# Sliding-window attention block with T5 bias, sinks, gating, residual and norm

A Trainium2 kernel in Tile, and a series of changes to it. Each change is traced through the code, then its result is given.

The kernel handles 4096 tokens in 16 blocks of 256: RMS-normalised projections to Q, K, V and a gate, windowed softmax attention with a T5 bias and sinks, gating, the output projection, the residual and a final norm. The fp32 operands of the projections, the value product and the output product are split into two fp16 halves and multiplied in three PE passes, those of the scores in two; later blocks compute the Q, gate and output products with seven block products in place of eight. Calls are queued by `at` into slots, 25 to a block, and inside a slot into the phases of `PHASES`; `emit` walks slots and phases in that order. SBUF and PSUM tiles come from tags with few buffers (`c` 2, `cc` 2, `mc` 4, `op` 4, `ws` 3, `r` 1), so a first write waits until an older tile of its tag has had its last access.

## The inputs

The reference program's inputs, by name, type and shape:

~~~text
x: float32 [1, 4096, 1024]
t5_table: float32 [32, 16]
norm_g: float32 [1, 1024]
final_g: float32 [1024]
a_w_in: float32 [1, 1024, 2560]
a_sinks: float32 [1, 16]
a_w_out: float32 [1, 1024, 1024]
b_mu: float32 [0, 6, 1024]
b_w_in: float32 [0, 1024, 4096]
b_w0: float32 [0, 1024]
b_w1: float32 [0, 1024, 64]
b_w2: float32 [0, 64, 1024]
b_a0: float32 [0, 1024]
b_a1: float32 [0, 1024, 64]
b_a2: float32 [0, 64, 1024]
b_k_k: float32 [0, 1024]
b_k_a: float32 [0, 1024]
b_r_k: float32 [0, 16, 64]
b_lnx_w: float32 [0, 1024]
b_lnx_b: float32 [0, 1024]
b_w_out: float32 [0, 1024, 1024]
c_w_in: float32 [0, 1024, 3632]
c_cmp_pos_k: float32 [0, 32, 64]
c_cmp_k_w1: float32 [0, 2048, 128]
c_cmp_k_w2: float32 [0, 128, 64]
c_cmp_pos_v: float32 [0, 32, 64]
c_cmp_v_w1: float32 [0, 2048, 128]
c_cmp_v_w2: float32 [0, 128, 64]
c_w_out: float32 [0, 1024, 1024]
d_w_in: float32 [0, 1024, 2560]
d_conv_w: float32 [0, 4, 1280]
d_conv_b: float32 [0, 1280]
d_gate_a_w: float32 [0, 16, 80, 80]
d_gate_a_b: float32 [0, 1280]
d_gate_x_w: float32 [0, 16, 80, 80]
d_gate_x_b: float32 [0, 1280]
d_lambda: float32 [0, 1280]
d_w_out: float32 [0, 1280, 1024]
~~~

## The kernel

This version passes the check below.

~~~python
import math
from contextlib import ExitStack
import numpy as np
import concourse.bass as bass
import concourse.tile as tile
from concourse import mybir
from concourse._compat import with_exitstack
F32 = mybir.dt.float32
F16 = mybir.dt.float16
I32 = mybir.dt.int32
AF = mybir.ActivationFunctionType
OP = mybir.AluOpType
AX = mybir.AxisListType
T = 4096
D = 1024
H = 16
G = 4
HD = 64
P = 128
KC = D // P
TB = 256
NTB = T // TB
WIN = 128
BUCKETS = 32
MAX_DIST = 128
EPS = 1e-6
BIG = 1e34
SX = 2.0 ** 6
SW = 2.0 ** 6
SQ = 2.0 ** 4
SP = 2.0 ** 10
SY = 2.0 ** 2
SO = 2.0 ** 8
PROJ = SX * SW
SCORE = SQ * SQ * math.sqrt(HD)
YS = SY / (SQ * SP * 2.0 * PROJ)
def one_hot_buckets():
    exact = BUCKETS // 2
    hot = np.zeros((BUCKETS, 2 * WIN), np.float32)
    for y in range(2 * WIN):
        d = (WIN - 1 - y) % WIN
        b = d
        if d >= exact:
            b = exact + int(math.log(d / exact) / math.log(MAX_DIST / exact) * (BUCKETS - exact))
            b = min(b, BUCKETS - 1)
        hot[b, y] = 1.0
    return hot
@with_exitstack
def tile_swa_block(ctx, tc, x, xt, t5, norm_g, final_g, w_q, w_kv, w_z, sinks, w_out, hot, out):
    nc = tc.nc
    NQ, NKV = H * HD, G * HD
    const = ctx.enter_context(tc.tile_pool(name="const", bufs=1))
    work = ctx.enter_context(tc.tile_pool(name="work", bufs=1))
    start = ExitStack()
    ramp = start.enter_context(tc.tile_pool(name="ramp", bufs=1))
    pools = {}
    def open_attn():
        start.close()
        pools["attn"] = ctx.enter_context(tc.tile_pool(name="attn", bufs=1, reuse_waits="tile"))
    def atile(shape, dt, tag, bufs):
        return pools["attn"].tile(shape, dt, tag=tag, name=tag, bufs=bufs)
    psum = ctx.enter_context(tc.tile_pool(name="psum", bufs=1, space=bass.MemoryType.PSUM))
    dram = ctx.enter_context(tc.tile_pool(name="dram", bufs=1, space=bass.MemoryType.DRAM))
    def ps(tag, bufs=1, shape=(P, 512), dt=F32):
        return psum.tile(list(shape), dt, tag=tag, name=tag, bufs=bufs)
    gs = const.tile([P, KC], F32, name="gs")
    mhalf = const.tile([P, 1], F32, name="mhalf")
    nc.vector.memset(mhalf, -0.5)
    warm = const.tile([P, 1], F32, name="warm")
    nc.scalar.activation(warm, mhalf, AF.Square)
    xin, xf = {}, {}
    def load_xin(tb):
        xi = work.tile([P, 2, D], F32, tag="xin", name="xin", bufs=1)
        for t in range(2):
            xin[tb, t] = xi[:, t, :]
            r0 = tb * TB + t * P
            nc.sync.dma_start(xin[tb, t], x[r0:r0 + P, :])
    def load_xf(tb):
        for i in range(2):
            xf[tb, i] = work.tile([P, 4, TB], F32, tag="xf", name="xf", bufs=2)
            nc.sync.dma_start(xf[tb, i], xt[tb, :, 4 * i:4 * i + 4, :])
    load_xin(0)
    load_xf(0)
    nc.scalar.dma_start(gs, norm_g.rearrange("(c p) -> p c", p=P))
    ORDER = (("11", "X"), ("s1", "Z"), ("s2", "X"), ("12", "W"), ("s3", "X"), ("s4", "Z"), ("22", "X"))
    LEFT = ("11", "s1", "s2", "12", "s3", "s4", "22")
    RIGHT = ("11", "t1", "t2", "21", "t3", "22", "t4")
    PLAIN = {"q": 2, "z": 3, "o": 3}
    BLOCKS = ("11", "12", "21", "22")
    NRES = 6
    HOME = {"11": 0, "21": 1, "22": 2, "12": 3}
    wq = [const.tile([P, 4, 2, 512], F16, name=f"wq{n}") for n in range(NRES)]
    wkv = const.tile([P, KC, 2, 512], F16, name="wkv")
    wqs = {n: dram.tile([P, 4, 2, 512], F16, name=f"wqs{n}") for n in range(NRES, 7)}
    wzs = {n: dram.tile([P, 4, 2, 512], F16, name=f"wzs{n}") for n in set(LEFT) | set(BLOCKS)}
    wos = {n: dram.tile([P, 4, 2, 512], F16, name=f"wos{n}") for n in set(RIGHT) | set(BLOCKS)}
    def split(hi, lo, f, scale):
        nc.scalar.activation(hi, f, AF.Copy, scale=scale)
        nc.vector.scalar_tensor_tensor(lo, f, scale, hi, op0=OP.mult, op1=OP.subtract)
    def load_kv(kc):
        st = work.tile([P, 512], F32, tag=("q00", "q01", "q10", "q11", "z00", "z01", "z10", "z11")[kc], name="wst",
                       bufs=1)
        nc.sync.dma_start(st, w_kv[kc * P:(kc + 1) * P, :])
        return st
    def load_pair(w, c, st):
        for j in range(2):
            nc.sync.dma_start(st[:, j, :], w[(4 * j + c) * P:(4 * j + c + 1) * P, :])
        return st
    def factor(name, left, st):
        def blk(i, j):
            return st[:, j - 1, (i - 1) * 512:i * 512] if left else st[:, i - 1, (j - 1) * 512:j * 512]
        if name[0] not in "st":
            return blk(int(name[0]), int(name[1]))
        dst, l, r, op = {"s1": ((2, 1), (2, 1), (2, 2), OP.add), "s2": ((2, 1), (2, 1), (1, 1), OP.subtract),
                         "s3": ((1, 1), (2, 2), (2, 1), OP.subtract), "s4": ((1, 2), (1, 2), (2, 1), OP.subtract),
                         "t1": ((1, 2), (1, 2), (1, 1), OP.subtract), "t2": ((1, 2), (2, 2), (1, 2), OP.subtract),
                         "t3": ((1, 1), (1, 2), (1, 1), OP.subtract), "t4": ((2, 1), (2, 1), (1, 2), OP.subtract)}[name]
        nc.gpsimd.tensor_tensor(blk(*dst), blk(*l), blk(*r), op=op)
        return blk(*dst)
    def g_of(name, left, c):
        return gs[:, 4 * int(name[1]) - 4 + c:4 * int(name[1]) - 3 + c] if left else SO
    def to_dram(where, c, f, scale):
        w = work.tile([P, 2, 512], F16, tag="op", name="wsp", bufs=4)
        split(w[:, 0], w[:, 1], f, scale)
        nc.scalar.dma_start(where[:, c], w)
    def plain_q(name, c, st):
        w = wq[HOME[name]]
        split(w[:, c, 0], w[:, c, 1], factor(name, True, st), g_of(name, True, c))
    def plain_z(name, raw):
        w = work.tile([P, 4, 2, 512], F16, tag="ws", name="ws", bufs=3)
        for c in range(4):
            split(w[:, c, 0], w[:, c, 1], factor(name, True, raw[c]), g_of(name, True, c))
        WS["z", name] = w
        nc.scalar.dma_start(wzs[name], w)
    def plain_o(c):
        st = load_pair(w_out, c, atile([P, 2, D], F32, "r", 1))
        for name in BLOCKS:
            to_dram(wos[name], c, factor(name, False, st), SO)
    def sums(w, c, left, to):
        st = work.tile([P, 2, D], F32, tag="xin", name="wst", bufs=1)
        load_pair(w, c, st)
        if left:
            for j in range(2):
                nc.scalar.activation(st[:, j, :], st[:, j, :], AF.Copy, scale=gs[:, 4 * j + c:4 * j + c + 1])
        for n, name in enumerate(LEFT if left else RIGHT):
            if name[0] in "st":
                to(n, name, c, factor(name, left, st))
    def sum_q(n, name, c, f):
        split(wq[n][:, c, 0], wq[n][:, c, 1], f, 1.0)
    def sum_z(n, name, c, f):
        to_dram(wzs[name], c, f, 1.0)
    def sum_o(n, name, c, f):
        to_dram(wos[name], c, f, SO)
    ji = const.tile([P, P], I32, name="ji")
    nc.gpsimd.iota(ji, pattern=[[1, P]], base=0, channel_multiplier=-1)
    ident = const.tile([P, P], F32, name="ident")
    nc.vector.tensor_scalar(ident, ji, 0.0, None, op0=OP.is_equal)
    own_m = const.tile([P, P], F16, name="own_m")
    nc.vector.tensor_scalar(own_m, ji, 0.0, None, op0=OP.is_ge)
    ij = const.tile([P, HD], I32, name="ij")
    for a in range(2):
        nc.gpsimd.iota(ij[a * HD:(a + 1) * HD], pattern=[[-1, HD]], base=0, channel_multiplier=1)
    sel = const.tile([P, HD], I32, name="sel")
    nc.vector.tensor_scalar(sel, ij, 0.0, None, op0=OP.is_ge)
    pre = const.tile([P, 2, P], F32, name="pre")
    nc.vector.memset(pre[:, 0, HD:], -BIG)
    nc.vector.memset(pre[:, 1, :HD], 0.0)
    for r in range(2):
        nc.vector.tensor_scalar(pre[:, r, r * HD:(r + 1) * HD], ij, 0.0, -BIG, op0=OP.is_lt, op1=OP.mult)
    nc.vector.tensor_scalar(gs, gs, SW, None, op0=OP.mult)
    xs = {}
    sq = {}
    def x_square(tb, t):
        sq[tb, t] = work.tile([P, 1], F32, tag="rs", name="rs", bufs=2)
        nc.scalar.activation(xin[tb, t], xin[tb, t], AF.Square, accum_out=sq[tb, t])
    def power(s, scale, eps, tag):
        ms = work.tile([P, 1], F32, tag=tag + "ms", name="ms", bufs=2)
        nc.vector.tensor_scalar(ms, s, scale, eps, op0=OP.mult, op1=OP.add)
        rr = work.tile([P, 1], F32, tag=tag + "rr", name="rr", bufs=2)
        nc.gpsimd.tensor_tensor(rr, ms, mhalf, op=OP.pow)
        return rr
    def x_factor(tb):
        for t in range(2):
            xs[tb, t] = power(sq.pop((tb, t)), 1.0 / (D * SX * SX), EPS / (SX * SX), "x")
    rows = {}
    def x_row(tb):
        p = ps("tp", 2)[:, 0:TB]
        for t in range(2):
            nc.tensor.transpose(p[:, t * P:(t + 1) * P], xs[tb, t].to_broadcast([P, P]), ident)
        rows[tb] = p
    def x_scale(tb, i):
        f = xf[tb, i]
        nc.vector.tensor_tensor(f, f, rows[tb][:, None, :].to_broadcast([P, 4, TB]), op=OP.mult)
    XB, XS = {}, {}
    def x_split(tb, i):
        d = work.tile([P, 4, 2, TB], F16, tag=f"xb{i}", name="xb", bufs=1)
        nc.scalar.activation(d[:, :, 0, :], xf[tb, i], AF.Copy)
        nc.vector.tensor_tensor(d[:, :, 1, :], xf[tb, i], d[:, :, 0, :], op=OP.subtract)
        XB[tb, i] = d
    def x_blk(tb, i, j):
        return xf[tb, i - 1][:, :, (j - 1) * P:j * P]
    SUM = {"t1": ((1, 2), (1, 2), (1, 1)), "t2": ((1, 2), (2, 2), (1, 2)),
           "t3": ((1, 1), (1, 2), (1, 1)), "t4": ((2, 1), (2, 1), (1, 2))}
    def x_sum(tb, n):
        dst, l, r = (x_blk(tb, *b) for b in SUM[n])
        nc.gpsimd.tensor_tensor(dst, l, r, op=OP.subtract)
    def x_sum_split(tb, n):
        s = x_blk(tb, *SUM[n][0])
        d = work.tile([P, 4, 2, P], F16, tag=f"x{n}", name="xs", bufs=1)
        nc.scalar.activation(d[:, :, 0, :], s, AF.Copy)
        nc.vector.tensor_tensor(d[:, :, 1, :], s, d[:, :, 0, :], op=OP.subtract)
        XS[tb, n] = d
    PASSES = ((0, 0), (0, 1), (1, 0))
    def right_x(tb, name, kc, xi):
        if name[0] == "t":
            return XS[tb, name][:, kc, xi, :]
        i, t = int(name[0]) - 1, int(name[1]) - 1
        return XB[tb, i][:, kc, xi, t * P:(t + 1) * P]
    WS = {}
    def load_s(key, name, src):
        WS[key, name] = work.tile([P, 4, 2, 512], F16, tag="ws", name="ws", bufs=3)
        nc.sync.dma_start(WS[key, name], src)
    def stream(key, name):
        return lambda kc, wi: WS[key, name][:, kc, wi, :]
    def left_q(name):
        n = LEFT.index(name)
        return (lambda kc, wi: wq[n][:, kc, wi, :]) if n < NRES else stream("q", name)
    def left_q_plain(name):
        return lambda kc, wi: wq[HOME[name]][:, kc, wi, :]
    def left_z(name):
        return stream("z", name)
    def product_t(tb, left, right, p, place, fresh):
        for c in range(4):
            k = 0
            for kc in range(4):
                for wi, xi in PASSES:
                    nc.tensor.matmul(place(p, c), left(kc, wi)[:, c * P:(c + 1) * P], right_x(tb, right, kc, xi),
                                     start=fresh and c == 0 and k == 0, stop=c == 3 and k == 11,
                                     skip_group_check=not fresh)
                    k += 1
    def place_q(p, c):
        return p.rearrange("p (b s c i) -> p b c s i", b=2, s=2, c=2)[:, c // 2, c % 2]
    def place_z(p, c):
        return p[:, c * P:(c + 1) * P]
    def xx(tb, xi, kc):
        return XB[tb, kc // 4][:, kc % 4, xi, :]
    def proj_k(tb, gp, p):
        k = 0
        for kc in range(KC):
            for wi, xi in PASSES:
                nc.tensor.matmul(p[:, gp * TB:(gp + 1) * TB], wkv[:, kc, wi, gp * P:(gp + 1) * P], xx(tb, xi, kc),
                                 start=k == 0, stop=k == 23)
                k += 1
    Q, V, Z = {}, {}, {}
    K = const.tile([P, 2, 2, 2, P + TB], F16, name="K")
    nc.vector.memset(K[:, :, :, :, TB:], 0.0)
    def copy_m(p, scale):
        m = work.tile([P, 512], F32, tag="mc", name="mc", bufs=4)
        nc.scalar.activation(m, p, AF.Copy, scale=scale)
        return m
    def add_m(p, m):
        c = work.tile([P, 512], F32, tag="cc", name="cc", bufs=2)
        nc.vector.tensor_tensor(c, p, m, op=OP.add)
        return c
    def add_mm(a, b):
        c = work.tile([P, 512], F32, tag="cc", name="cc", bufs=2)
        nc.gpsimd.tensor_tensor(c, a, b, op=OP.add)
        return c
    def done_q(tb, gp, t, f):
        q = work.tile([P, 2, 512], F16, tag=f"q{gp}{t}", name="q", bufs=1)
        for e in range(2):
            own, other = slice(e * HD, (e + 1) * HD), slice((1 - e) * HD, (2 - e) * HD)
            nc.scalar.activation(q[own, e], f[own], AF.Copy, scale=SQ / PROJ)
            nc.vector.scalar_tensor_tensor(q[other, e], f[own], SQ / PROJ, q[own, e], op0=OP.mult, op1=OP.subtract)
        Q[tb, gp, t] = q
    def evac_k(tb, p, e):
        if e == 0:
            nc.vector.tensor_copy(K[:, :, :, :, 0:P], K[:, :, :, :, TB:])
        pv = p.rearrange("p (g t) -> p g t", g=2)
        own, other = slice(e * HD, (e + 1) * HD), slice((1 - e) * HD, (2 - e) * HD)
        hi, lo = (K[own, e, hl, :, P:] for hl in range(2))
        nc.scalar.activation(hi, pv[own], AF.Copy, scale=SQ / PROJ)
        nc.vector.scalar_tensor_tensor(lo, pv[own], SQ / PROJ, hi, op0=OP.mult, op1=OP.subtract)
        nc.scalar.activation(K[other, e, 0, :, P:], pv[own], AF.Copy, scale=SQ / PROJ)
        nc.vector.tensor_copy(K[other, e, 1, :, P:], lo)
    def proj_v(tb, t, p):
        k = 0
        for kc in range(KC):
            for wi, xi in PASSES:
                nc.tensor.matmul(p[:, t * TB:(t + 1) * TB], xx(tb, xi, kc)[:, t * P:(t + 1) * P],
                                 wkv[:, kc, wi, NKV:], start=k == 0, stop=k == 23)
                k += 1
    VF, DV = {}, {}
    DF = {}
    def evac_v(tb, p):
        v = work.tile([P, 2, 2, NKV], F16, tag="v", name="v", bufs=2)
        V[tb] = v
        pv = p.rearrange("p (t f) -> p t f", t=2)
        f = work.tile([P, 2, NKV], F32, tag="vf", name="vf", bufs=2)
        VF[tb] = f
        nc.scalar.activation(f, pv, AF.Copy, scale=SQ / PROJ)
        nc.scalar.activation(v[:, :, 0, :], pv, AF.Copy, scale=SQ / PROJ)
        nc.vector.scalar_tensor_tensor(v[:, :, 1, :], pv, SQ / PROJ, v[:, :, 0, :], op0=OP.mult, op1=OP.subtract)
    def diff_v(tb):
        f = VF[tb]
        d = work.tile([P, 2, NKV], F32, tag="mc", name="df", bufs=4)
        if tb:
            nc.gpsimd.tensor_tensor(d[:, 0], f[:, 0], VF[tb - 1][:, 1], op=OP.subtract)
        else:
            nc.gpsimd.tensor_copy(d[:, 0], f[:, 0])
        nc.gpsimd.tensor_tensor(d[:, 1], f[:, 1], f[:, 0], op=OP.subtract)
        DF[tb] = d
    def split_dv(tb):
        d = DF.pop(tb)
        dv = work.tile([P, 2, 2, NKV], F16, tag="dv", name="dv", bufs=2)
        DV[tb] = dv
        nc.scalar.activation(dv[:, :, 0, :], d, AF.Copy)
        nc.vector.tensor_tensor(dv[:, :, 1, :], d, dv[:, :, 0, :], op=OP.subtract)
    def done_z(tb, gp, t, f):
        z = work.tile([P, 512], F32, tag=f"z{gp}{t}", name="z", bufs=1)
        nc.scalar.activation(z, f, AF.Tanh, scale=0.5 / PROJ)
        nc.vector.scalar_tensor_tensor(z, z, 1.0, f, op0=OP.add, op1=OP.mult)
        Z[tb, gp, t] = z
    bias = const.tile([P, H // 2, HD + P], F32, name="bias")
    sink = const.tile([P, G, 2, 2], F32, name="sink")
    gf = const.tile([P, D], F32, name="gf")
    def make_bias():
        th = const.tile([BUCKETS, H], F32, name="th")
        nc.sync.dma_start(th, t5)
        hb = work.tile([BUCKETS, 2 * WIN], F32, tag="mc", name="hb", bufs=4)
        nc.sync.dma_start(hb, hot)
        s1 = const.tile([P, H], F32, name="s1")
        nc.sync.dma_start(s1, bass.AP(tensor=sinks.tensor, offset=sinks.offset, ap=[[0, P], [1, H]]))
        pe = ps("tp", 2)
        nc.tensor.matmul(pe[:H, :2 * WIN], th, hb, start=True, stop=True)
        row = work.tile([H, 2 * WIN], F32, tag="cc", name="row", bufs=2)
        nc.vector.tensor_scalar(row, pe[:H, :2 * WIN], SCORE, None, op0=OP.mult)
        scr = dram.tile([H, HD, 2 * WIN], F32, name="scr")
        nc.sync.dma_start(scr, row[:, None, :].to_broadcast([H, HD, 2 * WIN]))
        for e in range(2):
            src = bass.AP(tensor=scr.tensor, offset=scr.offset + e * HD * 2 * WIN + HD - 1,
                          ap=[[2 * WIN - 1, HD], [2 * HD * 2 * WIN, H // 2], [1, HD + P]])
            nc.sync.dma_start(bias[e * HD:(e + 1) * HD], src)
        nc.sync.dma_start(gf, bass.AP(tensor=final_g.tensor, offset=final_g.offset, ap=[[0, P], [1, D]]))
        s4 = s1.rearrange("p (g c e) -> p g c e", g=G, c=2)
        for e in range(2):
            for r in range(2):
                nc.vector.tensor_scalar(sink[e * HD:(e + 1) * HD, :, r, :], s4[e * HD:(e + 1) * HD, :, :, e], -1.0,
                                        None, op0=OP.mult)
    class Pair:
        def __init__(self, tb, gp, t):
            self.tb, self.gp, self.t = tb, gp, t
            self.first = tb == 0 and t == 0
            self.s, self.pt, self.pm, self.c = {}, {}, {}, None
        def scores(self, e):
            for r in range(2):
                self.half(e, r)
        def half(self, e, r):
            q = Q[self.tb, self.gp, self.t]
            s = ps("s", 2, (P, 2, 256))
            for hp in range(2):
                lhs = q[:, e, (2 * hp + r) * P:(2 * hp + r + 1) * P]
                for hl in range(2):
                    k = K[:, e, hl, self.gp]
                    if r == 0:
                        rhs = k[:, self.t * P:self.t * P + 3 * HD]
                    else:
                        a = k[:, self.t * P + 3 * HD:self.t * P + 4 * HD]
                        rhs = bass.AP(tensor=a.tensor, offset=a.offset, ap=[a.ap[0], [-HD, 3], [1, HD]])
                    nc.tensor.matmul(s[:, hp, 0:3 * HD], lhs, rhs, start=hl == 0, stop=hl == 1)
            self.s[e, r] = s
        def post(self, e):
            g = 2 * self.gp + e
            if not self.c:
                self.c = atile([P, 8, P + 1], F32, "c", 2)
                self.m = work.tile([P, 8], F32, tag="m", name="m", bufs=3)
                self.l = work.tile([P, 8], F32, tag="l", name="l", bufs=3)
                sk = sink[:, 2 * self.gp:2 * self.gp + 2].rearrange("p g r c -> p (g r c)")
                nc.gpsimd.tensor_copy(self.c[:, :, P], sk)
            for r in range(2):
                s = self.s.pop((e, r))
                dst, src = s[:, :, 0:HD], s[:, :, 2 * HD:3 * HD]
                if r:
                    dst, src = src, dst
                nc.vector.copy_predicated(dst, sel[:, None, :].to_broadcast([P, 2, HD]), src)
                for hp in range(2):
                    u = 4 * e + 2 * r + hp
                    b = bias[:, 2 * g + hp, (1 - r) * HD:(1 - r) * HD + P]
                    sv = s[:, hp, r * HD:r * HD + P]
                    cu = self.c[:, u, :P]
                    if self.first:
                        nc.vector.tensor_tensor(cu, sv, b, op=OP.add)
                        sv, b = cu, pre[:, r, :]
                    nc.vector.tensor_tensor_reduce(out=cu, in0=sv, in1=b, scale=-1.0 / SCORE,
                                                   scalar=sink[:, g, r, hp:hp + 1], op0=OP.add, op1=OP.min,
                                                   accum_out=self.m[:, u:u + 1])
        def exps(self, e):
            for u in range(4 * e, 4 * e + 4):
                cu = self.c[:, u, :]
                nc.scalar.activation(cu, cu, AF.Exp, bias=self.m[:, u:u + 1], scale=-1.0,
                                     accum_out=self.l[:, u:u + 1])
        def normalise(self, e):
            rl = work.tile([P, 4], F32, tag="rl", name="rl", bufs=3)
            nc.vector.reciprocal(rl, self.l[:, 4 * e:4 * e + 4])
            for u in range(4):
                cu = self.c[:, 4 * e + u, :P]
                if u % 2:
                    nc.scalar.activation(cu, cu, AF.Copy, scale=rl[:, u:u + 1])
                else:
                    nc.vector.tensor_scalar(cu, cu, rl[:, u:u + 1], None, op0=OP.mult)
        def turn(self, e):
            p = ps("tp", 2)
            pv = p.rearrange("p (h q) -> p h q", h=4)
            for u in range(4):
                r, hp = divmod(u, 2)
                nc.tensor.transpose(pv[:, 2 * hp:2 * hp + 2, r * HD:(r + 1) * HD], self.c[:, 4 * e + u, :P], ident)
            w = atile([P, 2, 512], F16, f"pt{e}", 1)
            nc.scalar.activation(w[:, 0], p, AF.Copy, scale=SP)
            nc.vector.scalar_tensor_tensor(w[:, 1], p, SP, w[:, 0], op0=OP.mult, op1=OP.subtract)
            self.pt[e] = w
            self.pm[e] = atile([P, 2, 512], F16, f"pm{e}", 1)
            nc.vector.tensor_tensor(self.pm[e].rearrange("p l (h q) -> p (l h) q", h=4),
                                    w.rearrange("p l (h q) -> p (l h) q", h=4),
                                    own_m[:, None, :].to_broadcast([P, 8, P]), op=OP.mult)
        def values(self):
            o = ps("o")
            tb, t = self.tb, self.t
            if self.first:
                todo = [(self.pm, V[tb], 0)]
            else:
                todo = [(self.pt, V[tb] if t else V[tb - 1], 1 - t), (self.pm, DV[tb], t)]
            n = 3 * len(todo)
            k = 0
            for w, v, vt in todo:
                for vi, pi in PASSES:
                    for e in range(2):
                        g = 2 * self.gp + e
                        nc.tensor.matmul(o[e * HD:(e + 1) * HD, :], v[:, vt, vi, g * HD:(g + 1) * HD], w[e][:, pi],
                                         start=k == 0, stop=k == n - 1)
                    k += 1
            self.o = o
        def gate(self):
            y = atile([P, 512], F32, f"y{self.gp}{self.t}", 1)
            nc.vector.scalar_tensor_tensor(y, self.o, YS, Z[self.tb, self.gp, self.t], op0=OP.mult, op1=OP.mult)
            Y[self.tb, self.t, self.gp] = y
    Y = {}
    R = {}
    def load_r(tb):
        r = atile([P, 2, D], F32, "r", 1)
        for t in range(2):
            R[tb, t] = r[:, t, :]
            r0 = tb * TB + t * P
            nc.sync.dma_start(R[tb, t], x[r0:r0 + P, :])
    YO = {}
    YSUM = {"s1": ((1, 0), (1, 0), (1, 1), OP.add), "s2": ((1, 0), (1, 0), (0, 0), OP.subtract),
            "s4": ((0, 1), (0, 1), (1, 0), OP.subtract), "s3": ((1, 0), (1, 1), (1, 0), OP.subtract)}
    def sum_y(tb, name):
        dst, l, r, op = YSUM[name]
        nc.gpsimd.tensor_tensor(Y[(tb, *dst)], Y[(tb, *l)], Y[(tb, *r)], op=op)
    def split_y(tb, name):
        s = Y[(tb, *YSUM[name][0])] if name in YSUM else Y[tb, int(name[0]) - 1, int(name[1]) - 1]
        YO[name] = work.tile([P, 2, 512], F16, tag="op", name="yo", bufs=4)
        nc.scalar.activation(YO[name][:, 0], s, AF.Copy)
        nc.vector.tensor_tensor(YO[name][:, 1], s, YO[name][:, 0], op=OP.subtract)
    def product_o(left, right, p, fresh):
        k = 0
        for c in range(4):
            for wi, yi in PASSES:
                nc.tensor.matmul(p, YO[left][:, yi, c * P:(c + 1) * P], right(c, wi), start=fresh and k == 0,
                                 stop=k == 11, skip_group_check=not fresh)
                k += 1
    def res(tb, t, eh):
        return R[tb, t][:, eh * 512:(eh + 1) * 512]
    CS = 1.0 / (SY * SO)
    def add_p(tb, t, eh, p):
        r = res(tb, t, eh)
        nc.vector.scalar_tensor_tensor(r, p, CS, r, op0=OP.mult, op1=OP.add)
    def add_c(tb, t, eh, m):
        r = res(tb, t, eh)
        nc.gpsimd.tensor_tensor(r, r, m, op=OP.add)
    def out_square(tb, t):
        junk = work.tile([P, D], F16, tag="op", name="junk", bufs=4)
        sq["o", tb, t] = work.tile([P, 1], F32, tag="ss", name="ss", bufs=2)
        nc.scalar.activation(junk, R[tb, t], AF.Square, accum_out=sq["o", tb, t])
    def out_factor(tb, t):
        R[tb, t, "rr"] = power(sq.pop(("o", tb, t)), 1.0 / D, EPS, "o")
    def out_store(tb, t):
        r = R[tb, t]
        nc.vector.scalar_tensor_tensor(r, r, R[tb, t, "rr"], gf, op0=OP.mult, op1=OP.mult)
        r0 = tb * TB + t * P
        nc.sync.dma_start(out[r0:r0 + P, :], r)
    SLOTS = 25
    total = SLOTS * (NTB + 1) + 30
    PHASES = ("bank", "attn", "sum", "split", "soft", "load", "main", "scores")
    work_of = [{n: [] for n in PHASES} for _ in range(total)]
    def at(phase, s, f, *a):
        work_of[s][phase].append(lambda: f(*a))
    banks = {}
    def bank(key, name):
        banks[key] = ps(f"p{name}")
        return banks[key]
    def filler(slots, key, name, f, evac):
        at("main", slots[0], lambda: f(0, bank(key, name)))
        at("main", slots[1], lambda: f(1, banks[key]))
        for i, e in enumerate(evac):
            at("bank", slots[1] + 1 + i, lambda e=e: e(banks[key]))
    def chain(slots, key, names, f, steps):
        def go(n):
            b = "XZW".index(ORDER[n][1])
            p = bank((key, b), names[b]) if n in (0, 1, 3) else banks[key, b]
            f(n, p)
        for n, s in enumerate(slots):
            at("main", s, go, n)
            at("bank", s + 1, lambda n=n: steps[n](banks[key, "XZW".index(ORDER[n][1])]))
    def chain_t(S, tb, key, names, left, place, done):
        keep = {}
        k = key
        def copy(name):
            return lambda p: keep.update({name: copy_m(p, 1.0)})
        def add(name, m):
            return lambda p: keep.update({name: add_m(p, keep[m])})
        steps = [copy("m1"), copy("m5"), copy("u2"), add("11", "m1"), copy("u3"), add("12", "u2"),
                 lambda p: done(tb, 1, 0, p)]
        chain(S[k], (key, tb), names,
              lambda n, p: product_t(tb, left(LEFT[n]), RIGHT[n], p, place, n in (0, 1, 3)), steps)
        at("sum", S[k + "p22"], lambda: keep.update({"22": add_mm(keep["u3"], keep["m5"])}))
        for gp, t in ((0, 0), (0, 1), (1, 1)):
            at("split", S[f"{k}s{gp + 1}{t + 1}"], lambda gp=gp, t=t: done(tb, gp, t, keep[f"{gp + 1}{t + 1}"]))
    def plain(slots, key, names, f, done):
        for b, (i, j) in enumerate(((1, 1), (1, 2), (2, 1), (2, 2))):
            def go(k, b=b, i=i, j=j):
                if k == 1:
                    bank((key, b), names[b])
                f(i, j, k, banks[key, b], k == 1)
            for k in (1, 2):
                at("main", slots[2 * b + k - 1], go, k)
            at("bank", slots[2 * b + 1] + 1, lambda b=b, i=i, j=j: done(i - 1, j - 1, banks[key, b]))
    def plain_t(slots, tb, key, names, left, place, done):
        plain(slots, (key, tb), names,
              lambda i, j, k, p, fresh: product_t(tb, left(f"{i}{k}"), f"{k}{j}", p, place, fresh),
              lambda gp, t, p: done(tb, gp, t, p))
    STEADY = {
        "q": (0, 1, 3, 5, 6, 4, 9), "k": (7, 8), "v": (10, 12), "z": (11, 13, 14, 15, 17, 16, 20),
        "o": (43, 44, 46, 48, 49, 47, 52),
        "qplain": (0, 1, 2, 3, 4, 5, 6, 6), "zplain": (11, 13, 14, 15, 16, 17, 20, 20),
        "oplain": (43, 44, 46, 47, 48, 49, 50, 50),
        "qp22": 12, "qs11": 7, "qs12": 12, "qs22": 13, "vd": 14, "dv": 19,
        "zp22": 20, "zs11": 17, "zs12": 29, "zs22": 29,
        "op": (49, 47, 52, 53), "on": (53, 55), "om": (54, 57), "os": (55, 58), "res": 40,
        "ysum": {"s1": 40, "s2": 43, "s4": 44, "s3": 46},
        "ysplit": {"11": 40, "s1": 41, "12": 43, "s2": 44, "s4": 45, "s3": 47, "22": 49},
        "yplain": {"11": 40, "12": 41, "21": 44, "22": 45},
        "pairs": {(0, 0): (11, 12, 14, 15, 20, 13, 14, 17, 20, 22, 24, 25),
                  (1, 0): (17, 18, 21, 26, 28, 20, 21, 23, 24, 26, 30, 31),
                  (0, 1): (22, 23, 25, 30, 33, 24, 25, 27, 29, 32, 35, 38),
                  (1, 1): (26, 27, 31, 34, 36, 30, 31, 33, 34, 36, 38, 39)},
        "xload": 5, "xq": (11, 12), "xm": 13, "xr": 14, "xscale": (15, 17), "xsplit": (16, 19),
        "xsum": {"t1": 17, "t2": 23, "t3": 25, "t4": 26}, "xsumsplit": {"t1": 22, "t2": 24, "t3": 26, "t4": 28},
    }
    SHORT = (0, 1, 2, 3, 5, 2, 3, 4, 5, 7, 8, 9)
    def moved(pairs, by):
        return {p: tuple(s + d for s in v) for (p, v), d in zip(pairs.items(), by)}
    FIRST = dict(STEADY, k=(0, 1), v=(2, 3), qplain=(4, 5, 6, 7, 8, 9, 10, 10), vd=5, dv=6,
                 zplain=(11, 12, 13, 14, 15, 16, 17, 17), xload=8, pairs=moved(STEADY["pairs"], (7, 5, 4, 2)))
    LAST = dict(STEADY, vd=13, dv=15, zs12=18, zp22=19, zs22=20,
                pairs={p: tuple(s + d for d in SHORT) for p, s in zip(STEADY["pairs"], (11, 14, 17, 20))},
                o=(31, 32, 33, 35, 36, 34, 37), op=(34, 35, 35, 37), on=(37, 38), om=(37, 38), os=(38, 39), res=33,
                ysum={"s1": 30, "s2": 31, "s4": 32, "s3": 33},
                ysplit={"11": 29, "s1": 30, "12": 31, "s2": 31, "s4": 32, "s3": 34, "22": 34})
    def block(tb):
        s0 = SLOTS * tb
        plan = {0: FIRST, NTB - 1: LAST}.get(tb, STEADY)
        def there(v):
            if isinstance(v, dict):
                return {k: there(a) for k, a in v.items()}
            return tuple(s0 + s for s in v) if isinstance(v, tuple) else s0 + v
        S = {k: there(v) for k, v in plan.items()}
        isplain = {n: tb < m for n, m in PLAIN.items()}
        if isplain["q"]:
            plain_t(S["qplain"], tb, "q", "cabc" if tb == 0 else "abca", left_q_plain, place_q, done_q)
        else:
            for n in range(NRES, 7):
                at("load", S["q"][n] - 4, load_s, "q", LEFT[n], wqs[n])
            chain_t(S, tb, "q", "abc", left_q, place_q, done_q)
        filler(S["k"], ("k", tb), "a" if tb == 0 else "b", lambda a, p: proj_k(tb, a, p),
               [lambda p, e=e: evac_k(tb, p, e) for e in range(2)])
        filler(S["v"], ("v", tb), "b" if tb == 0 else "c", lambda a, p: proj_v(tb, a, p), [lambda p: evac_v(tb, p)])
        at("sum", S["vd"], diff_v, tb)
        at("split", S["dv"], split_dv, tb)
        if isplain["z"]:
            slots = S["zplain"]
            for b, s in zip(BLOCKS, (slots[0] - 4, slots[0] - 3, slots[4] - 4, slots[5] - 4)):
                if tb:
                    at("load", s, load_s, "z", b, wzs[b])
            plain_t(slots, tb, "z", "abca" if tb == 0 else "baba", left_z, place_z, done_z)
        else:
            for n, s in enumerate(S["z"]):
                at("load", s - 4, load_s, "z", LEFT[n], wzs[LEFT[n]])
            chain_t(S, tb, "z", "bac", left_z, place_z, done_z)
        for (gp, t), (sc0, po0, ex0, no0, tu0, sc1, po1, ex1, no1, tu1, va, ga) in S["pairs"].items():
            pr = Pair(tb, gp, t)
            for e, (sc, po, ex, no, tu) in enumerate(((sc0, po0, ex0, no0, tu0), (sc1, po1, ex1, no1, tu1))):
                at("scores", sc, pr.scores, e)
                at("attn", po, pr.post, e)
                at("soft", ex, pr.exps, e)
                at("soft", no, pr.normalise, e)
                at("attn", tu, pr.turn, e)
            at("attn", va, pr.values)
            at("attn", ga, pr.gate)
        if isplain["o"]:
            slots = S["oplain"]
            for n, (b, s) in enumerate(zip(("11", "21", "12", "22") * 2, slots)):
                at("load", s - 4, load_s, ("o", n), b, wos[b])
            for b, s in S["yplain"].items():
                at("split", s, split_y, tb, b)
            plain(slots, ("o", tb), "cbac" if tb + 1 < PLAIN["z"] else "cabc",
                  lambda i, j, k, p, fresh: product_o(f"{i}{k}", stream(("o", 4 * i + 2 * j + k - 7), f"{k}{j}"), p,
                                                      fresh),
                  lambda t, eh, p: add_p(tb, t, eh, p))
        else:
            for n, s in enumerate(S["o"]):
                at("load", s - 4, load_s, "o", RIGHT[n], wos[RIGHT[n]])
            for n, s in S["ysum"].items():
                at("sum", s, sum_y, tb, n)
            for n, s in S["ysplit"].items():
                at("split", s, split_y, tb, n)
            keep = {}
            def copy(name):
                return lambda p: keep.update({name: copy_m(p, CS)})
            steps = [copy(0), copy(1), copy(2), lambda p: add_p(tb, 0, 0, p), copy(3), lambda p: add_p(tb, 0, 1, p),
                     lambda p: add_p(tb, 1, 0, p)]
            chain(S["o"], ("o", tb), "cab", lambda n, p: product_o(LEFT[n], stream("o", RIGHT[n]), p, n in (0, 1, 3)),
                  steps)
            for i, (t, eh) in enumerate(((0, 0), (1, 1), (0, 1), (1, 1))):
                at("sum", S["op"][i], lambda i=i, t=t, eh=eh: add_c(tb, t, eh, keep[i]))
        at("load", S["res"], load_r, tb)
        for t in range(2):
            at("soft", S["on"][t], out_square, tb, t)
            at("soft", S["om"][t], out_factor, tb, t)
            at("split", S["os"][t], out_store, tb, t)
        if tb + 1 < NTB:
            at("load", S["xload"], load_xin, tb + 1)
            at("load", S["xload"], load_xf, tb + 1)
            for t in range(2):
                at("soft", S["xq"][t], x_square, tb + 1, t)
            at("soft", S["xm"], x_factor, tb + 1)
            at("attn", S["xr"], x_row, tb + 1)
            for i in range(2):
                at("split", S["xscale"][i], x_scale, tb + 1, i)
                at("split", S["xsplit"][i], x_split, tb + 1, i)
            if tb + 1 >= min(PLAIN["q"], PLAIN["z"]):
                for n in SUM:
                    at("sum", S["xsum"][n], x_sum, tb + 1, n)
                    at("split", S["xsumsplit"][n], x_sum_split, tb + 1, n)
    for tb in range(NTB):
        block(tb)
    for t in range(2):
        x_square(0, t)
    x_factor(0)
    x_row(0)
    for i in range(2):
        x_scale(0, i)
    kv = [load_kv(kc) for kc in range(KC)]
    raw = {}
    for c in range(4):
        st = (work.tile([P, 2, D], F32, tag="ws", name="wst", bufs=3) if c < 3 else
              ramp.tile([P, 2, D], F32, tag="raw3", name="wst", bufs=1))
        raw["q", c] = load_pair(w_q, c, st)
    for c in range(3):
        raw["z", c] = load_pair(w_z, c, ramp.tile([P, 2, D], F32, tag=f"raw{c}", name="wst", bufs=1))
    for i in range(2):
        x_split(0, i)
        for kc in range(4 * i, 4 * i + 4):
            split(wkv[:, kc, 0], wkv[:, kc, 1], kv[kc], gs[:, kc:kc + 1])
    for name in BLOCKS:
        for c in range(4):
            plain_q(name, c, raw["q", c])
    raw["z", 3] = load_pair(w_z, 3, ramp.tile([P, 2, D], F32, tag="raw3", name="wst", bufs=1))
    for n, name in enumerate(BLOCKS):
        at("split", (6, 7, 9, 11)[n], lambda name=name: plain_z(name, [raw["z", c] for c in range(4)]))
    at("load", 8, make_bias)
    work_of[18]["bank"].insert(0, open_attn)
    at("load", 12, lambda: nc.sync.dma_start(wqs[6], wq[HOME["22"]]))
    for c in range(4):
        at("split", (18, 22, 25, 28)[c], plain_o, c)
        at("soft", SLOTS + (13, 17, 21, 25)[c], sums, w_q, c, True, sum_q)
        at("soft", 2 * SLOTS + (13, 17, 21, 25)[c], sums, w_z, c, True, sum_z)
        at("soft", 3 * SLOTS + (13, 17, 21, 25)[c], sums, w_out, c, False, sum_o)
    def emit(slots):
        for s in slots:
            for n in PHASES:
                for f in work_of[s][n]:
                    f()
    emit(range(total))
def kernel(**inputs):
    import concourse.bacc as bacc
    from concourse.bass_utils import run_bass_kernel_spmd
    nc = bacc.Bacc("TRN2", target_bir_lowering=False, num_devices=1, dynamic_dma_scratch_size=1024)
    arrays, args = {}, []
    def give(name, a):
        a = np.ascontiguousarray(a)
        arrays[name] = a
        args.append(nc.dram_tensor(name, a.shape, mybir.dt.from_np(a.dtype), kind="ExternalInput").ap())
    def rows(a):
        return np.asarray(a, np.float32)
    x = rows(inputs["x"]).reshape(T, D)
    w = rows(inputs["a_w_in"]).reshape(D, -1)
    nq, nkv = H * HD, G * HD
    def heads(a):
        return a.reshape(D, 2, 2, H // G, HD).transpose(0, 1, 3, 2, 4).reshape(D, nq)
    give("in_x", x)
    give("in_xt", x.reshape(NTB, TB, KC, P).transpose(0, 3, 2, 1))
    for n in ("t5_table", "norm_g", "final_g"):
        give(f"in_{n}", rows(inputs[n]).reshape(-1) if n != "t5_table" else rows(inputs[n]))
    give("in_wq", heads(w[:, :nq]))
    give("in_wkv", w[:, nq:nq + 2 * nkv])
    give("in_wz", heads(w[:, nq + 2 * nkv:]))
    give("in_a_sinks", rows(inputs["a_sinks"]).reshape(H))
    give("in_wo", rows(inputs["a_w_out"]).reshape(2, 2, H // G, HD, D).transpose(0, 2, 1, 3, 4).reshape(nq, D))
    give("in_hot", one_hot_buckets())
    args.append(nc.dram_tensor("out_0", (T, D), F32, kind="ExternalOutput").ap())
    with tile.TileContext(nc, schedule_with_timeline_sim=True) as tc:
        tile_swa_block(tc, *args)
    r = run_bass_kernel_spmd(nc, [arrays], core_ids=[0])
    return np.asarray(r.results[0]["out_0"]).reshape(1, T, D)
~~~

## The check

Each version is built for the chip and then run in the instruction-level simulator with its race detector on. The run must end, and the outputs must be finite and agree with the reference within bounds. A version can fail by a data race (a PSUM bank conflict among them), a semaphore race, a deadlock, NaN or inf, wrong values, a read of memory that it has not written, or a refusal by the build. The simulator fills memory that was never written with NaN and refuses most reads of bytes that still belong to an earlier tile. Tile gives a tile its slot at its first write; tiles of one tag take their slots in the order in which the code first writes them, while other ready work may be reordered; a deadlock over slots is found when the kernel is built.

## Change 1, to the kernel above

~~~diff
--- before.py
+++ after.py
@@ -88,6 +88,7 @@
     PLAIN = {"q": 2, "z": 3, "o": 3}
     BLOCKS = ("11", "12", "21", "22")
     NRES = 6
+    STATIC = 75
     HOME = {"11": 0, "21": 1, "22": 2, "12": 3}
     wq = [const.tile([P, 4, 2, 512], F16, name=f"wq{n}") for n in range(NRES)]
     wkv = const.tile([P, KC, 2, 512], F16, name="wkv")
@@ -691,7 +692,10 @@
             for n in PHASES:
                 for f in work_of[s][n]:
                     f()
-    emit(range(total))
+    emit(range(STATIC))
+    with tc.manual_schedule(engines={mybir.EngineType.PE, mybir.EngineType.Activation, mybir.EngineType.DVE,
+                                     mybir.EngineType.Pool}):
+        emit(range(STATIC, total))
 def kernel(**inputs):
     import concourse.bacc as bacc
     from concourse.bass_utils import run_bass_kernel_spmd
~~~

From slot 75 on, PE, Activation, DVE and Pool work is emitted inside `tc.manual_schedule`, while earlier slots stay with the scheduler. Two things are to be checked: whether every `c` tile that `Pair.post` first writes waits only on `turn` calls that PE can reach in code order, and whether the `op` tiles shared by `split_y` and `sum_o` are freed without waiting on work queued behind them.

Pool's `nc.gpsimd.tensor_copy(self.c[:, :, P], sk)` first writes a `c` tile, PE's transposes in `turn` read it last, and there are two buffers. `STEADY` posts at slots 12, 18, 23 and 27, with last turns at 22, 28, 33 and 36. The first three posts need turns at 8, 11 and 22, earlier in code. Slot 27 needs `turn(0)` of pair (1, 0) at 28. Its `normalise` is at 26, and between that `post` and that turn PE holds at most the previous block's last output product, which uses a split of 24 and a bank copied at 25, so nothing behind that `post` is needed. In `LAST`, slots 18 and 21 emit the turn before the post.

`sum_o` writes four `op` tiles at each of slots 88, 92, 96 and 100. Block 2's `split_y` calls at 90, 91, 94 and 95 hold all four buffers, so Activation waits at 96. `YO["11"]` is last read by PE's product at 96, whose bank was emptied at 92; PE needs nothing behind Activation's wait. Each `sum_o` tile then leaves by `nc.scalar.dma_start(where[:, c], w)`, issued before the next tile's split.

Verdict: it passes the check.

Result: the version passed the check.

## Change 2, to the kernel above

This one passes the check and is taken as given; a later change starts from it.

~~~diff
--- before.py
+++ after.py
@@ -88,6 +88,7 @@
     PLAIN = {"q": 2, "z": 3, "o": 3}
     BLOCKS = ("11", "12", "21", "22")
     NRES = 6
+    STATIC = 0
     HOME = {"11": 0, "21": 1, "22": 2, "12": 3}
     wq = [const.tile([P, 4, 2, 512], F16, name=f"wq{n}") for n in range(NRES)]
     wkv = const.tile([P, KC, 2, 512], F16, name="wkv")
@@ -643,7 +644,7 @@
             at("load", S["xload"], load_xf, tb + 1)
             for t in range(2):
                 at("soft", S["xq"][t], x_square, tb + 1, t)
-            at("soft", S["xm"], x_factor, tb + 1)
+            at("attn", S["xm"], x_factor, tb + 1)
             at("attn", S["xr"], x_row, tb + 1)
             for i in range(2):
                 at("split", S["xscale"][i], x_scale, tb + 1, i)
@@ -692,6 +693,9 @@
                 for f in work_of[s][n]:
                     f()
     emit(range(total))
+    with tc.manual_schedule(engines={mybir.EngineType.PE, mybir.EngineType.Activation, mybir.EngineType.DVE,
+                                     mybir.EngineType.Pool}):
+        pass
 def kernel(**inputs):
     import concourse.bacc as bacc
     from concourse.bass_utils import run_bass_kernel_spmd
~~~

## Change 3, on top of change 2

~~~diff
--- before.py
+++ after.py
@@ -274,16 +274,18 @@
             nc.scalar.activation(q[own, e], f[own], AF.Copy, scale=SQ / PROJ)
             nc.vector.scalar_tensor_tensor(q[other, e], f[own], SQ / PROJ, q[own, e], op0=OP.mult, op1=OP.subtract)
         Q[tb, gp, t] = q
-    def evac_k(tb, p, e):
-        if e == 0:
-            nc.vector.tensor_copy(K[:, :, :, :, 0:P], K[:, :, :, :, TB:])
+    def evac_k(tb, p):
+        nc.vector.tensor_copy(K[:, :, :, :, 0:P], K[:, :, :, :, TB:])
         pv = p.rearrange("p (g t) -> p g t", g=2)
-        own, other = slice(e * HD, (e + 1) * HD), slice((1 - e) * HD, (2 - e) * HD)
-        hi, lo = (K[own, e, hl, :, P:] for hl in range(2))
-        nc.scalar.activation(hi, pv[own], AF.Copy, scale=SQ / PROJ)
-        nc.vector.scalar_tensor_tensor(lo, pv[own], SQ / PROJ, hi, op0=OP.mult, op1=OP.subtract)
-        nc.scalar.activation(K[other, e, 0, :, P:], pv[own], AF.Copy, scale=SQ / PROJ)
-        nc.vector.tensor_copy(K[other, e, 1, :, P:], lo)
+        half = [slice(e * HD, (e + 1) * HD) for e in range(2)]
+        for e in range(2):
+            hi, lo = (K[half[e], e, hl, :, P:] for hl in range(2))
+            nc.scalar.activation(hi, pv[half[e]], AF.Copy, scale=SQ / PROJ)
+            nc.vector.scalar_tensor_tensor(lo, pv[half[e]], SQ / PROJ, hi, op0=OP.mult, op1=OP.subtract)
+        for e in range(2):
+            other = half[1 - e]
+            nc.scalar.activation(K[other, e, 0, :, P:], pv[half[e]], AF.Copy, scale=SQ / PROJ)
+            nc.vector.tensor_copy(K[other, e, 1, :, P:], K[half[e], e, 1, :, P:])
     def proj_v(tb, t, p):
         k = 0
         for kc in range(KC):
@@ -503,8 +505,7 @@
     def filler(slots, key, name, f, evac):
         at("main", slots[0], lambda: f(0, bank(key, name)))
         at("main", slots[1], lambda: f(1, banks[key]))
-        for i, e in enumerate(evac):
-            at("bank", slots[1] + 1 + i, lambda e=e: e(banks[key]))
+        at("bank", slots[1] + 1, lambda: evac(banks[key]))
     def chain(slots, key, names, f, steps):
         def go(n):
             b = "XZW".index(ORDER[n][1])
@@ -545,18 +546,19 @@
         "o": (43, 44, 46, 48, 49, 47, 52),
         "qplain": (0, 1, 2, 3, 4, 5, 6, 6), "zplain": (11, 13, 14, 15, 16, 17, 20, 20),
         "oplain": (43, 44, 46, 47, 48, 49, 50, 50),
-        "qp22": 12, "qs11": 7, "qs12": 12, "qs22": 13, "vd": 14, "dv": 19,
-        "zp22": 20, "zs11": 17, "zs12": 29, "zs22": 29,
-        "op": (49, 47, 52, 53), "on": (53, 55), "om": (54, 57), "os": (55, 58), "res": 40,
-        "ysum": {"s1": 40, "s2": 43, "s4": 44, "s3": 46},
-        "ysplit": {"11": 40, "s1": 41, "12": 43, "s2": 44, "s4": 45, "s3": 47, "22": 49},
+        "qp22": 9, "qs11": 7, "qs12": 6, "qs22": 15, "vd": 14, "dv": 18,
+        "zp22": 20, "zs11": 18, "zs12": 29, "zs22": 26,
+        "op": (50, 48, 49, 55), "on": (52, 56), "om": (54, 58), "os": (58, 61), "res": 40,
+        "ysum": {"s1": 41, "s2": 43, "s4": 44, "s3": 46},
+        "ysplit": {"11": 40, "s1": 42, "12": 41, "s2": 44, "s4": 45, "s3": 47, "22": 49},
         "yplain": {"11": 40, "12": 41, "21": 44, "22": 45},
-        "pairs": {(0, 0): (11, 12, 14, 15, 20, 13, 14, 17, 20, 22, 24, 25),
-                  (1, 0): (17, 18, 21, 26, 28, 20, 21, 23, 24, 26, 30, 31),
-                  (0, 1): (22, 23, 25, 30, 33, 24, 25, 27, 29, 32, 35, 38),
-                  (1, 1): (26, 27, 31, 34, 36, 30, 31, 33, 34, 36, 38, 39)},
-        "xload": 5, "xq": (11, 12), "xm": 13, "xr": 14, "xscale": (15, 17), "xsplit": (16, 19),
-        "xsum": {"t1": 17, "t2": 23, "t3": 25, "t4": 26}, "xsumsplit": {"t1": 22, "t2": 24, "t3": 26, "t4": 28},
+        "pairs": {(0, 0): (10, 11, 14, 20, 22, 12, 13, 17, 18, 20, 25, 27),
+                  (1, 0): (16, 17, 21, 22, 27, 18, 21, 23, 24, 26, 29, 31),
+                  (0, 1): (22, 23, 25, 26, 33, 24, 25, 28, 29, 32, 36, 38),
+                  (1, 1): (26, 28, 30, 35, 37, 29, 30, 33, 35, 37, 39, 40)},
+        "xload": 5, "xq": (11, 11), "xm": 12, "xr": 13, "xscale": (14, 14), "xsplit": (16, 19),
+        "xsum": {"t1": 17, "t2": 22, "t3": 26, "t4": 27},
+        "xsumsplit": {"t1": 19, "t2": 24, "t3": 29, "t4": 28},
     }
     SHORT = (0, 1, 2, 3, 5, 2, 3, 4, 5, 7, 8, 9)
     def moved(pairs, by):
@@ -565,12 +567,13 @@
                  zplain=(11, 12, 13, 14, 15, 16, 17, 17), xload=8, pairs=moved(STEADY["pairs"], (7, 5, 4, 2)))
     LAST = dict(STEADY, vd=13, dv=15, zs12=18, zp22=19, zs22=20,
                 pairs={p: tuple(s + d for d in SHORT) for p, s in zip(STEADY["pairs"], (11, 14, 17, 20))},
-                o=(31, 32, 33, 35, 36, 34, 37), op=(34, 35, 35, 37), on=(37, 38), om=(37, 38), os=(38, 39), res=33,
+                o=(31, 32, 33, 35, 36, 34, 37), op=(34, 35, 35, 37), on=(37, 38), om=(38, 39), os=(38, 39), res=32,
                 ysum={"s1": 30, "s2": 31, "s4": 32, "s3": 33},
                 ysplit={"11": 29, "s1": 30, "12": 31, "s2": 31, "s4": 32, "s3": 34, "22": 34})
+    NEXT_TO_LAST = dict(STEADY, op=(49, 48, 47, 51), on=(50, 54), om=(51, 55), os=(52, 56))
     def block(tb):
         s0 = SLOTS * tb
-        plan = {0: FIRST, NTB - 1: LAST}.get(tb, STEADY)
+        plan = {0: FIRST, NTB - 2: NEXT_TO_LAST, NTB - 1: LAST}.get(tb, STEADY)
         def there(v):
             if isinstance(v, dict):
                 return {k: there(a) for k, a in v.items()}
@@ -584,8 +587,8 @@
                 at("load", S["q"][n] - 4, load_s, "q", LEFT[n], wqs[n])
             chain_t(S, tb, "q", "abc", left_q, place_q, done_q)
         filler(S["k"], ("k", tb), "a" if tb == 0 else "b", lambda a, p: proj_k(tb, a, p),
-               [lambda p, e=e: evac_k(tb, p, e) for e in range(2)])
-        filler(S["v"], ("v", tb), "b" if tb == 0 else "c", lambda a, p: proj_v(tb, a, p), [lambda p: evac_v(tb, p)])
+               lambda p: evac_k(tb, p))
+        filler(S["v"], ("v", tb), "b" if tb == 0 else "c", lambda a, p: proj_v(tb, a, p), lambda p: evac_v(tb, p))
         at("sum", S["vd"], diff_v, tb)
         at("split", S["dv"], split_dv, tb)
         if isplain["z"]:
@@ -637,7 +640,7 @@
         at("load", S["res"], load_r, tb)
         for t in range(2):
             at("soft", S["on"][t], out_square, tb, t)
-            at("soft", S["om"][t], out_factor, tb, t)
+            at("attn", S["om"][t], out_factor, tb, t)
             at("split", S["os"][t], out_store, tb, t)
         if tb + 1 < NTB:
             at("load", S["xload"], load_xin, tb + 1)
@@ -692,10 +695,10 @@
             for n in PHASES:
                 for f in work_of[s][n]:
                     f()
-    emit(range(total))
+    emit(range(STATIC))
     with tc.manual_schedule(engines={mybir.EngineType.PE, mybir.EngineType.Activation, mybir.EngineType.DVE,
                                      mybir.EngineType.Pool}):
-        pass
+        emit(range(STATIC, total))
 def kernel(**inputs):
     import concourse.bacc as bacc
     from concourse.bass_utils import run_bass_kernel_spmd
~~~

All slots move into `tc.manual_schedule`, `evac_k` handles both halves in one call, `out_factor` moves to `attn`, and the slot tables are retimed. Two things are to be checked: whether in `FIRST` the fourth `ws` tile of `plain_z` gets its slot without waiting on PE work behind `x_row`, and whether `c` tiles are free at each `post` without needing a later `normalise`.

`plain_z` first writes its `ws` tiles on Activation, in `split` of slots 6, 7, 9 and 11, and the tag has 3 buffers. The fourth, "22", needs "11", "12" or "21" released. By `zplain` in `FIRST` their last reads are at slots 13, 14 and 17, so it waits for PE's `main` work of slot 13. `"xq": (11, 11)` puts both `x_square` calls in `soft` of slot 11, behind that write. `"xr": 13` puts `x_row` in `attn` of slot 13, ahead of that slot's `main`.

All slots now keep code order. Activation waits at slot 11 for PE's product at 13. PE stands before it at `x_row`, which needs `xs` from `x_factor` at 12, which needs the `x_square` calls queued behind Activation's wait. Three of three buffers stay held.

`c` has a second circle: `FIRST` posts pair (0, 1) at slot 27 in `attn`, while pair (0, 0) still needs DVE's `normalise(0)` in that slot's `soft` before its turn at 29. PE stops at 13, so `ws` is met first.

Verdict: it deadlocks.

Result: the version deadlocked.

~~~text
DeadlockException: Deadlock detected!
Tile xin_1804 (needed by I-1805, InstDMACopy from kernel.py::77) is waiting for a slot of tag 'xin' (without tag= or offset=, a tile's tag is its name) of pool 'work' (bufs=1); all of that tag's slots are held by xin_583.
Tile xf_1807 (needed by I-1808, InstDMACopy from kernel.py::81) is waiting for a slot of tag 'xf' (without tag= or offset=, a tile's tag is its name) of pool 'work' (bufs=2); all of that tag's slots are held by xf_586, xf_588.
Tile ws_823 (needed by I-824, InstActivation from kernel.py::99) is waiting for a slot of tag 'ws' (without tag= or offset=, a tile's tag is its name) of pool 'work' (bufs=3); all of that tag's slots are held by ws_461, ws_520, ws_658.
If the tiles on a line above must be live at the same time, raise bufs= for their tag or give some of them another tag.
[cut]
~~~

## Change 4, on top of change 1

~~~diff
--- before.py
+++ after.py
@@ -545,18 +545,19 @@
         "o": (43, 44, 46, 48, 49, 47, 52),
         "qplain": (0, 1, 2, 3, 4, 5, 6, 6), "zplain": (11, 13, 14, 15, 16, 17, 20, 20),
         "oplain": (43, 44, 46, 47, 48, 49, 50, 50),
-        "qp22": 12, "qs11": 7, "qs12": 12, "qs22": 13, "vd": 14, "dv": 19,
-        "zp22": 20, "zs11": 17, "zs12": 29, "zs22": 29,
-        "op": (49, 47, 52, 53), "on": (53, 55), "om": (54, 57), "os": (55, 58), "res": 40,
-        "ysum": {"s1": 40, "s2": 43, "s4": 44, "s3": 46},
-        "ysplit": {"11": 40, "s1": 41, "12": 43, "s2": 44, "s4": 45, "s3": 47, "22": 49},
+        "qp22": 9, "qs11": 7, "qs12": 6, "qs22": 15, "vd": 14, "dv": 18,
+        "zp22": 20, "zs11": 18, "zs12": 29, "zs22": 26,
+        "op": (50, 48, 49, 55), "on": (52, 56), "om": (54, 58), "os": (58, 61), "res": 40,
+        "ysum": {"s1": 41, "s2": 43, "s4": 44, "s3": 46},
+        "ysplit": {"11": 40, "s1": 42, "12": 41, "s2": 44, "s4": 45, "s3": 47, "22": 49},
         "yplain": {"11": 40, "12": 41, "21": 44, "22": 45},
-        "pairs": {(0, 0): (11, 12, 14, 15, 20, 13, 14, 17, 20, 22, 24, 25),
-                  (1, 0): (17, 18, 21, 26, 28, 20, 21, 23, 24, 26, 30, 31),
-                  (0, 1): (22, 23, 25, 30, 33, 24, 25, 27, 29, 32, 35, 38),
-                  (1, 1): (26, 27, 31, 34, 36, 30, 31, 33, 34, 36, 38, 39)},
-        "xload": 5, "xq": (11, 12), "xm": 13, "xr": 14, "xscale": (15, 17), "xsplit": (16, 19),
-        "xsum": {"t1": 17, "t2": 23, "t3": 25, "t4": 26}, "xsumsplit": {"t1": 22, "t2": 24, "t3": 26, "t4": 28},
+        "pairs": {(0, 0): (10, 11, 14, 20, 22, 12, 13, 17, 18, 20, 25, 27),
+                  (1, 0): (16, 17, 21, 22, 27, 18, 21, 23, 24, 26, 29, 31),
+                  (0, 1): (22, 23, 25, 26, 33, 24, 25, 28, 29, 32, 36, 38),
+                  (1, 1): (26, 28, 30, 35, 37, 29, 30, 33, 35, 37, 39, 40)},
+        "xload": 5, "xq": (11, 11), "xm": 12, "xr": 13, "xscale": (14, 14), "xsplit": (16, 19),
+        "xsum": {"t1": 17, "t2": 22, "t3": 26, "t4": 27},
+        "xsumsplit": {"t1": 19, "t2": 24, "t3": 29, "t4": 28},
     }
     SHORT = (0, 1, 2, 3, 5, 2, 3, 4, 5, 7, 8, 9)
     def moved(pairs, by):
~~~

The change retimes the `STEADY` slot table, with `FIRST` and `LAST` inheriting the entries they do not override, while slots from 75 on stay in manual order. Two things are to be checked: whether the second-to-last block's `out_store` precedes, in code order, everything in `LAST` that needs the single `r` buffer, and whether the two `cc` buffers are released before each `add_m` and `add_mm`.

`r` has one buffer. Block 14 runs on `STEADY`, whose `"os": (58, 61)` puts its two `out_store` calls, counted from block 15's start, in `split` of slots 33 and 36, on DVE. `LAST` keeps `res=33`, so `load_r` of block 15 is queued in slot 33. Its `o` entry places product 5 at slot 34, so `add_p(tb, 0, 1, p)` stands in `bank` of slot 35, also on DVE.

These slots are beyond 75, so DVE keeps code order. The load needs the buffer of block 14, which is held until the store of `out_store(14, 1)` at slot 36. DVE meets block 15's `add_p` at 35 first, and that reads `res(tb, t, eh)` from the tile the load has yet to write. DVE waits for the load, the load waits for the buffer, and the buffer waits for a DVE instruction behind that `add_p`. One of one is held, so the circle is closed.

`cc` holds: Z's "11" lives from slot 16 to 18, "12" from 17 to 29 and "22" from 20 to 26, and the next first write is at 30.

Verdict: it deadlocks.

Result: the version deadlocked.

~~~text
DeadlockException: Deadlock detected!
Tile r_23704 (needed by I-23705, InstDMACopy from kernel.py::454) is waiting for a slot of tag 'r' (without tag= or offset=, a tile's tag is its name) of pool 'attn' (bufs=1); all of that tag's slots are held by r_22979.
If the tiles on a line above must be live at the same time, raise bufs= for their tag or give some of them another tag.
  line 727, in kernel: with tile.TileContext(nc, schedule_with_timeline_sim=True) as tc:
~~~

## Change 5, on top of change 1

~~~diff
--- before.py
+++ after.py
@@ -88,7 +88,7 @@
     PLAIN = {"q": 2, "z": 3, "o": 3}
     BLOCKS = ("11", "12", "21", "22")
     NRES = 6
-    STATIC = 75
+    STATIC = 0
     HOME = {"11": 0, "21": 1, "22": 2, "12": 3}
     wq = [const.tile([P, 4, 2, 512], F16, name=f"wq{n}") for n in range(NRES)]
     wkv = const.tile([P, KC, 2, 512], F16, name="wkv")
~~~

The change sets `STATIC` to 0, so all slots, including the first blocks, are emitted inside `tc.manual_schedule`. Two things are to be checked: whether under `FIRST` each `post` finds a `c` buffer whose remaining `normalise` and `turn` work lies ahead of it in engine order, and whether `x_split` can wait for `xb0` and `xb1` without blocking the `zplain` matmuls that still read them.

`moved(STEADY["pairs"], (7, 5, 4, 2))` posts pairs (0, 0), (1, 0) and (0, 1) first at slots 19, 23 and 27. The two `c` buffers are held by (0, 0) until `turn(1)` at 29 and by (1, 0) until `turn(0)` at 33. The turn at 29 reads what `normalise(1)` scales at slot 27, through `nc.vector.reciprocal` and `tensor_scalar` on DVE. That call is in `soft`; the `post` of (0, 1) is in `attn` of the same slot, which `PHASES` emits earlier.

With `STATIC = 0`, DVE keeps this order. Pool's copy has no buffer for the third `c`, so DVE stops at `tensor_tensor_reduce` into that tile. `normalise(1)` is behind it, PE's turn at 29 lacks its input, and two of two buffers stay held: the circle is closed.

`x_split` is no obstacle. Activation waits at slot 16 for `xb0`, last read by PE's `zplain` products at 17. Their bank `a` was emptied at 13 and scores begin at 18, so PE gets there. `xb1` at slot 19 finds its readers done.

Verdict: it deadlocks.

Result: the version deadlocked.

~~~text
DeadlockException: Deadlock detected!
Tile wst_2289 (needed by I-2290, InstDMACopy from kernel.py::108) is waiting for a slot of tag 'xin' of pool 'work' (bufs=1); all of that tag's slots are held by xin_1792.
Tile c_1546 (needed by I-1549, InstTensorCopy from kernel.py::380) is waiting for a slot of tag 'c' (without tag= or offset=, a tile's tag is its name) of pool 'attn' (bufs=2); all of that tag's slots are held by c_1287, c_1363.
Tile ws_2306 (needed by I-2307, InstDMACopy from kernel.py::223) is waiting for a slot of tag 'ws' (without tag= or offset=, a tile's tag is its name) of pool 'work' (bufs=3); all of that tag's slots are held by ws_1983, ws_2046, ws_2230.
[cut]
~~~

## Change 6, on top of change 1

~~~diff
--- before.py
+++ after.py
@@ -88,7 +88,7 @@
     PLAIN = {"q": 2, "z": 3, "o": 3}
     BLOCKS = ("11", "12", "21", "22")
     NRES = 6
-    STATIC = 75
+    STATIC = 105
     HOME = {"11": 0, "21": 1, "22": 2, "12": 3}
     wq = [const.tile([P, 4, 2, 512], F16, name=f"wq{n}") for n in range(NRES)]
     wkv = const.tile([P, KC, 2, 512], F16, name="wkv")
~~~

The change raises `STATIC` from 75 to 105, so manual order begins five slots into the fifth block. Two things are to be checked: whether `mc`, `cc` and `op` tiles live across slot 105 are released by work that the manual streams do not hold back, and whether each later `post` gets its `c` buffer from `turn` calls that PE can reach in code order.

Slot 105 is offset 5 of block 4. By then `copy_m` has filled three of four `mc` buffers, at 101, 102 and 104. `u3` takes the fourth at 107, after `u2` and `m1` are read at 105 and 106; `m5` and `u3` are read at 112. Block 3's two `cc` tiles, written at 92 and 95, are read by `done_z` at 104, so `add_m` at 105 waits on scheduler-ordered work. Block 2's `op` tiles have their last PE reads at 100, and the last `sum_o` tiles leave by DMAs of slot 100. The `cc` and `op` releases were emitted before 105, and `u3` at 107 finds an `mc` buffer free.

Block 3's last two `c` tiles are posted at 98 and 102, and PE's turns free them at 108 and 111. Block 4 posts at 112, 118, 123 and 127. The first three need turns at 108, 111 and 122, earlier in code. The fourth needs the turn at 128. Its `normalise` is at 126, and PE's one product between that post and that turn, at 127, uses a split of 124 and a bank copied at 125. In `LAST` each turn sharing a slot with a post is emitted first.

Verdict: it passes the check.

Result: the version passed the check.

## Change 7, on top of change 1

~~~diff
--- before.py
+++ after.py
@@ -480,7 +480,7 @@
         r = res(tb, t, eh)
         nc.gpsimd.tensor_tensor(r, r, m, op=OP.add)
     def out_square(tb, t):
-        junk = work.tile([P, D], F16, tag="op", name="junk", bufs=4)
+        junk = work.tile([P, D], F16, tag="cc", name="junk", bufs=2)
         sq["o", tb, t] = work.tile([P, 1], F32, tag="ss", name="ss", bufs=2)
         nc.scalar.activation(junk, R[tb, t], AF.Square, accum_out=sq["o", tb, t])
     def out_factor(tb, t):
~~~

The change allocates the `junk` output of `out_square` from the two-buffer tag `cc` instead of the four-buffer tag `op`. Two things are to be checked: whether a `cc` buffer is free at each `out_square` without waiting on a `done_z` behind it in Activation's order, and whether `junk` is released before the next block's `add_m` needs its `cc` buffer.

`"on": (53, 55)` puts block 2's `out_square` calls in `soft` of slots 103 and 105, and Activation's Square is the first write of `junk`. Block 3 is the first with the seven-product gate, by `PLAIN = {"q": 2, "z": 3, "o": 3}`. Its `add_m` for "12" fills a `cc` buffer at 92 and its `add_mm` for "22" fills the other at 95. `"zs12": 29, "zs22": 29` place their readers, two `done_z` calls, in `split` of slot 104.

From slot 75 Activation keeps code order. At 103 it needs a `cc` buffer for `junk`, and two of two are held. Each is freed only after `done_z` reads it, beginning with `nc.scalar.activation(z, f, AF.Tanh, scale=0.5 / PROJ)` on Activation at 104. That instruction is queued behind the Square, so neither moves.

The other direction holds. Block 1's second `junk`, at 80, is touched only by its own Square, whose `r` rows were finished at 76. DVE's `add_m` at 81 therefore gets that buffer. The circle at 103 stops Activation.

Verdict: it deadlocks.

Result: the version deadlocked.

~~~text
DeadlockException: Deadlock detected!
Tile r_7092 (needed by I-7093, InstDMACopy from kernel.py::454) is waiting for a slot of tag 'r' (without tag= or offset=, a tile's tag is its name) of pool 'attn' (bufs=1); all of that tag's slots are held by r_5587.
Tile ws_6756 (needed by I-6757, InstDMACopy from kernel.py::223) is waiting for a slot of tag 'ws' (without tag= or offset=, a tile's tag is its name) of pool 'work' (bufs=3); all of that tag's slots are held by ws_6449, ws_6600, ws_6684.
Tile xin_7895 (needed by I-7896, InstDMACopy from kernel.py::77) is waiting for a slot of tag 'xin' (without tag= or offset=, a tile's tag is its name) of pool 'work' (bufs=1); all of that tag's slots are held by xin_6451.
[cut]
~~~
